# A change to a kernel

A Trainium2 kernel in raw Bass. Each change is traced through the code before it is run; then its result is given, and at the end why.

## The inputs

From the reference program:

~~~python
D_MODEL = 1024
BATCH = 1
SEQ = 256
DEPTH = 1
MIX_WIDTH = D_MODEL
MLSTM_WIDTH = MIX_WIDTH // 2
MLSTM_HEADS = 4
MLSTM_HEAD_DIM = MLSTM_WIDTH // MLSTM_HEADS
MLSTM_CHUNK = 128
MLSTM_M_INIT = -1e30
HYENA_WIDTH = MIX_WIDTH - MLSTM_WIDTH
HYENA_GROUPS = 4
HYENA_GROUP_DIM = HYENA_WIDTH // HYENA_GROUPS
HYENA_ORDER = 2
HYENA_DIRS = 2
HYENA_BANDS = 16
HYENA_EMB_DIM = 1 + 2 * HYENA_BANDS
HYENA_FILTER_HIDDEN = 64
HYENA_WINDOW_SHIFT = 0.05
HYENA_SLOW_DECAY = -math.log(1e-2) / 1.5
HYENA_FAST_DECAY = -math.log(1e-2) / 0.3
SHORT_CONV = 3
N_GATE_COLS = 4 * MLSTM_HEADS
PROJ_COLS = 4 * MLSTM_WIDTH + N_GATE_COLS + (HYENA_ORDER + 1) * HYENA_WIDTH
N_EXPERTS = 16
EC_CAPACITY_FACTOR = 2
EXPERT_FF = 2 * D_MODEL
RMS_EPS = 1e-6
DEPTH_2 = 2
CTX_LEN = 256
GRID_W = 64
HEAD_DIM = 64
NA_HEADS = 6
NA_WIN_ROWS = 8
NA_WIN_COLS = 16
GLA_HEADS = 4
GLA_DK = 32
GLA_DV = 64
GLA_RANK = 16
GLA_GATE_NORM = 16.0
GLA_CHUNK = 64
GQA_Q_HEADS = 6
GQA_KV_HEADS = 2
Q_BLOCK = 128
def setup_inputs(seed=0):
    out = dict(first_inputs(seed))
    for name, value in second_inputs(seed + 1).items():
        if name != "x":
            out[name + "_2"] = value
    return out
def setup_inputs(seed=0):
    import zlib
    import numpy as np
    out = dict(_drawn_inputs(seed))
    spreads = {}
    factors = {'g_mix': 4.938,
     'conv_qk_b': 23.071,
     'mlstm_norm_g': 8.0,
     'hy_freq': 3.54,
     'hyena_norm_g': 5.263,
     'g_ffn': 3.836,
     'g_final': 3.102,
     'ctx_2': 4.089,
     'b_ada_2': 5.517,
     'na_rpb_2': 64.0,
     'gla_wa2_2': 6.03,
     'gla_ba_2': 57.158,
     'gla_norm_w_2': 8.0,
     'gqa_qnorm_w_2': 8.0,
     'gqa_knorm_w_2': 8.0}
    for name, (base, spread) in spreads.items():
        noise = np.random.default_rng([zlib.crc32(name.encode()), seed]).standard_normal(out[name].shape)
        drawn = base * np.exp(spread * noise) if base else spread * noise
        out[name] = jnp.asarray(drawn.astype(out[name].dtype))
    for name, factor in factors.items():
        out[name] = (out[name] * factor).astype(out[name].dtype)
    return out
~~~

## The kernel

This version passes the check below. Parts that the changes do not touch are left out, as marked.

~~~python
from contextlib import ExitStack
import concourse.bass as bass
from concourse import mybir
import numpy as np
ALU = mybir.AluOpType
ACT = mybir.ActivationFunctionType
AX = mybir.AxisListType
F32 = mybir.dt.float32
P = 128
D = 1024
KD = D // P
T = 256
TT = T // P
W = 512
H = 4
NG = 16
NE = 16
CAP = 2 * T // NE
FF = 2 * D
EPS = 1e-6
LN_EPS = 1e-5
NEG = -1e30
SLOT = 4096
RING = 4
ALPHA = 4.0 ** 0.25
NB = 8
TWO_PI = [6.28125, 8117 / 2 ** 22]
# ... lines 28 to 33 left out
COLS = COLS1 + [("c2", 16)] + [(f"{n}_{l}", w) for l in range(2) for n, w in COLS2]
def offsets(parts):
    at, out = 0, {}
    for name, width in parts:
        out[name] = (at, at + width)
        at += width
    return out, at
# ... lines 41 to 46 left out
def tables():
# ... lines 48 to 57 left out
    t["slots"] = np.tile(np.arange(CAP), (P, 1))
    s = np.arange(T, dtype=f8)
    ang = 2 * np.pi * np.outer(s, s) / (2 * T)
    def tiles(a):
        return a.reshape(TT, P, -1).transpose(1, 0, 2).reshape(P, -1)
# ... lines 63 to 82 left out
    t["neg_col"] = np.tile(np.where((c[None] >= c0[:, None]) & (c[None] < c0[:, None] + 16), 0, NEG), (2, 1))
# ... lines 84 to 86 left out
    t["rope_c"], t["rope_s"] = np.tile(np.cos(an).T, (2, 1)), np.tile(np.sin(an).T, (2, 1))
# ... lines 88 to 102 left out
def features():
    t = np.linspace(0.0, 1.0, T, dtype=np.float32)[:, None]
    w = (2.0 * np.pi * np.arange(T, dtype=np.float32)[:, None] / T).astype(np.float32)
    bands = np.linspace(1e-4, 15, 16, dtype=np.float32)[None]
    z = np.concatenate([t, np.cos(bands * w), -np.sin(bands * w)], -1)
    return np.ascontiguousarray(z.T.astype(np.float32))
def build(nc, I, out):
    ctx = ExitStack()
    with ctx:
        def sb(name, shape):
            return ctx.enter_context(nc.sbuf_tensor(name, shape, F32))
        def sem(name):
            return ctx.enter_context(nc.semaphore(name))
# ... lines 116 to 122 left out
        XC = sb("XC", [P, KD, 2 * T])
        xT = XC[:, :, 0:T]
        arena = sb("arena", [P, 28700])
        def at(start, *shape):
            n = int(np.prod(shape))
            v = arena[:, start:start + n]
            if len(shape) == 2:
                v = v.rearrange("p (a b) -> p a b", b=shape[1])
            if len(shape) == 3:
                v = v.rearrange("p (a b c) -> p a b c", b=shape[1], c=shape[2])
            return v
        def pc(name, j=0, n=1):
            a = pcol[name][0] + j
            return par[:, a:a + n]
        def tb(name):
            return tab[:, slice(*tcol[name])]
        ident, ones = tb("ident"), tb("ones")
# ... lines 140 to 143 left out
        def bc(ap, axis, *shape):
            return ap.unsqueeze(axis).to_broadcast([ap.shape[0], *shape])
        E = at(0, 4 * H, T)
        def KS(o, which, n, k=1):
            return at(((2 * o + which) * TT + n) * W, k * W)
        KR, KI = at(4096, 2 * TT, W), at(6144, 2 * TT, W)
        KB = at(8192, 2, W)
        hxp = at(9216, 12, T + 2)
        Y = at(9216, 2 * TT, W)
# ... lines 153 to 174 left out
        G = at(27640, TT, NG)
        LF, AB, LG, FI, AC, MX, EM = (at(27672 + 16 * i, TT, 2, H) for i in range(7))
        MD, MF = at(27784, TT, 2, H), at(27800, TT, 2, H)
# ... lines 178 to 198 left out
        CT = at(11264, 4, T)
# ... lines 200 to 205 left out
        def tb2(name):
            return arena[:, slice(*tcol2[name])]
# ... lines 208 to 214 left out
        U = at(2400, KD, 2 * T)
        ex = at(2400, 2, 2 * T)
        hat = at(3424, 2, 2, T)
        AT = at(4448, 8, T)
        naq, nak, nav = at(6496, 3, 2 * T), at(8032, 3, 2 * T), at(9568, 4, 384)
# ... lines 220 to 222 left out
        HID = at(6496, 22, 2 * T)
        oT = at(17760, KD, 2 * T)
        gsq, S0, grt, ktok = at(17760, 2, 2 * T), at(18784, 2, T), at(20320, 2, 2 * T), at(21344, 4, P)
        grow = at(20320, 5, P)
        WW = at(21856, 42, 64)
        la, B, og, AB2 = at(24544, 2, 2 * T), at(25568, 2, 2 * T), at(26592, 2, 2 * T), at(26592, 2, 2 * T)
        dgt = at(24544, 448)
        sarg, khat, qe = at(27616, 4, T), at(27616, 2, T), at(28128, 2, T)
        Pr, PT = at(24544, 3, 2 * T), at(26080, 2, 4, P)
        mu, rs2, sga = at(24544, 2 * T), at(25056, 2 * T), at(25568, 2, 2 * T)
        ps = [ctx.enter_context(nc.psum_tensor(f"ps{b}", [P, 512], F32)) for b in range(NB)]
# ... lines 234 to 236 left out
        def open_bank(pe, name):
            n = len(place)
            assert name not in place, name
            b, use = place[name] = (n % NB, n // NB)
            if use:
                pe.wait_ge(free[b], use)
            return ps[b]
        def close_bank(ins, name):
            ins.then_inc(full[place[name][0]], 1)
        def read_bank(eng, name):
            b, use = place[name]
            eng.wait_ge(full[b], use + 1)
            return ps[b]
        def chain(eng, own):
            said = {}
            def count(s):
                said[s.name] = said.get(s.name, 0) + 1
                return said[s.name]
            def step(ins, sem=None, frees=None):
                if frees is not None:
                    b, use = place[frees]
                    sem, value = free[b], use + 1
                else:
                    sem = sem or own
                    value = count(sem)
                ins.then_inc(sem, 1)
                eng.wait_ge(sem, value)
            def tell(sem):
                count(sem)
                eng.sem_inc(sem, 1)
# ... lines 267 to 274 left out
        pad_ready, gsq_used, gsqrt_ready = sem("pads_ready"), sem("gqa_squares_used"), sem("gqa_square_roots")
# ... lines 276 to 311 left out
        def cols(w, a, n):
            return w.rearrange("(k p) n -> p k n", p=P)[:, :, a:a + n]
        def rows(w, a, n):
            return w.rearrange("(k p) n -> p k n", p=P)[:, a:a + n, :]
# ... lines 316 to 323 left out
        UNITS = 16
        GROUPS = NE // 4
# ... lines 326 to 330 left out
        def moe_source(kind, u, i):
            e, f = 4 * i + u // 4, 512 * (u % 4)
            if kind == "down":
                return I["w_down"][0, e, f:f + 512, :].rearrange("(k p) n -> p k n", p=P)
            return I["w_" + kind][0, e].rearrange("(k p) n -> p k n", p=P)[:, :, f:f + 512]
        def moe_slot(m):
            n = n_before + m
            v = ring[:, n % RING, :]
            return (v.rearrange("p (a b) -> p a b", b=D if moe[m][0] == "down" else 512), landed[n % RING], n // RING + 1)
        stream += [("expert", None)] * (GROUPS * len(moe))
        for l in range(2):
            wi, wo = I["w_in_2"][l], I["w_out_2"][l]
            stream += [(n + str(l), cols(wi, a, w)) for n, a, w in
                       (("gl_qkv", 1152, 512), ("gl_g", 1664, 288), ("ga_q", 1952, 384), ("ga_kv", 2336, 256),
                        ("na_q", 0, 384), ("na_k", 384, 384), ("na_v", 768, 384))]
            stream += [(f"wo{j}{l}", cols(wo, 512 * j, 512)) for j in range(2)]
            stream += [(f"fi{j}{l}", I["w_ffn_in_2"][l].rearrange("(k p) (h n) -> p k h n", p=P, h=2)[:, :, :, 256 * j:256 * j + 256])
                       for j in range(11)]
            stream += [(f"fo{m}{l}", I["w_ffn_out_2"][l].rearrange("(k p) n -> p k n", p=P)[:, :, P * m:P * m + P]) for m in range(KD)]
        STREAMS = [[0, 1], [0]]
        RUNS = [[0, 1], [2]]
        LEVELS = [256, 128, 64, 32, 16, 8, 4, 2, 1]
# ... lines 353 to 358 left out
        def slot(n, src):
            a = src.shape[1]
            b = int(np.prod(src.shape[2:]))
            return ring[:, n % RING, 0:a * b].rearrange("p (a b) -> p a b", b=b)
# ... lines 363 to 365 left out
        def ada_steps(tiles, rows, turn):
            at_step = [0]
            def take_steps(count=1):
                for _ in range(count):
                    i = at_step[0]
                    at_step[0] += 1
                    assert i <= len(tiles)
                    if i < len(tiles):
                        rows(*tiles[i])
                    if i:
                        turn(*tiles[i - 1])
            return take_steps
        def pe_second(pe, take, release, release_with):
            mm, tr = nc.tensor.matmul, nc.tensor.transpose
            for l in range(2):
                L = str(l)
                nq = (2 - l) * T
                def fm(name, w, c, n, width=P, src=U, kt=KD, modulated=None):
                    b = open_bank(pe, name + L)
                    for k in range(kt):
                        if modulated is not None:
                            pe.wait_ge(u_ready, KD * modulated + k + 1)
                        m = mm(b[0:width, 0:n], w[:, k, c:c + width], src[:, k, 0:n], start=(k == 0), stop=(k == kt - 1))
                    close_bank(m, name + L)
                def tm(name, w, c, width, t, b, o):
                    for k in range(KD):
                        m = mm(b[:, o:o + width], U[:, k, P * t:P * t + P], w[:, k, c:c + width], start=(k == 0), stop=(k == KD - 1))
                    return m
                w = take("gl_qkv" + L)
                fm("gl_q", w, 0, nq, modulated=2 * l)
                fm("gl_k", w, P, 2 * T)
                for t in range(0, 4, 2):
                    b = open_bank(pe, f"gl_v{t}{L}")
                    for i in range(2):
                        m = tm("gl_v", w, 2 * P, T, t + i, b, T * i)
                    close_bank(m, f"gl_v{t}{L}")
                release_with(f"gl_v2{L}")
                w = take("gl_g" + L)
                fm("gl_g0", w, 0, nq)
                fm("gl_g1", w, P, nq)
                fm("gl_lr", w, 2 * P, 2 * T, 32)
                release_with("gl_lr" + L)
                w = take("ga_q" + L)
                for c in range(3):
                    fm(f"ga_q{c}", w, P * c, nq)
                release_with("ga_q2" + L)
                w = take("ga_kv" + L)
                fm("ga_k0", w, 0, 2 * T)
                b = open_bank(pe, "ga_k1" + L)
                for i in range(2):
                    for k in range(KD):
                        m = mm(b[64 * i:64 * i + 64, :], w[:, k, 64 * (1 - i):64 * (1 - i) + 64], U[:, k, :], start=(k == 0), stop=(k == 7))
                close_bank(m, "ga_k1" + L)
                b = open_bank(pe, "ga_v" + L)
                for t in range(4):
                    m = tm("ga_v", w, P, P, t, b, P * t)
                close_bank(m, "ga_v" + L)
                release_with("ga_v" + L)
                for n, width in (("na_q", nq), ("na_k", 2 * T)):
                    w = take(n + L)
                    for c in range(3):
                        fm(f"{n}{c}", w, P * c, width)
                    release_with(f"{n}2{L}")
                w = take("na_v" + L)
                for t in range(4):
                    b = open_bank(pe, f"na_v{t}{L}")
                    close_bank(tm("na_v", w, 0, 384, t, b, 0), f"na_v{t}{L}")
                release_with(f"na_v3{L}")
                pe.wait_ge(proj_ready, l + 1)
                pe.wait_ge(s_tab2, 48)
                for d in range(2):
                    b = open_bank(pe, f"z{d}{L}")
                    close_bank(mm(b[:], wa2[0:32, l, d, :], gllr[0:32, :], start=True, stop=True), f"z{d}{L}")
                for q, chunks in enumerate(((0, 1, 2), (3, 4))):
                    nj = nq // P if q == 0 else 4
                    b = open_bank(pe, f"gn{q}{L}")
                    for i, c in enumerate(chunks):
                        pe.wait_ge(gsq_ready, 5 * l + c + 1)
                        for j in range(nj):
                            m = mm(b[32 * j:32 * j + 32, P * i:P * i + P], halves, gsq[:, c % 2, P * j:P * j + P], start=True, stop=True)
                        if c < 2:
                            m.then_inc(gsq_used, 1)
                    close_bank(m, f"gn{q}{L}")
                for c in range(5):
                    nj = nq // P if c < 3 else 4
                    pe.wait_ge(groot_ready, 2 * l + (1 if c < 3 else 2))
                    b = open_bank(pe, f"gb{c}{L}")
                    for j in range(nj):
                        m = mm(b[:, P * j:P * j + P], spread[0:32 * nj, j, :], grow[0:32 * nj, c, :], start=True, stop=True)
                    close_bank(m, f"gb{c}{L}")
                for c in range(5):
                    pe.wait_ge(gnorm_ready, 5 * l + c + 1)
                    b = open_bank(pe, f"rot{c}{L}")
                    close_bank(mm(b[:, 0:T], tb2("rope_r"), gaq[:, c, 0:T], start=True, stop=True), f"rot{c}{L}")
                pe.wait_ge(khat_ready, l + 1)
                b = open_bank(pe, "kt" + L)
                for d in range(2):
                    for t in range(2):
                        m = tr(b[:, P * (2 * d + t):P * (2 * d + t) + P], khat[:, d, P * t:P * t + P], ident)
                close_bank(m, "kt" + L)
                pe.wait_ge(ktok_ready, l + 1)
                b = open_bank(pe, "S" + L)
                for d in range(2):
                    for t in range(2):
                        m = mm(b[:, T * d:T * d + T], ktok[:, 2 * d + t, :], glv[:, 2 + t, :], start=(t == 0), stop=(t == 1))
                close_bank(m, "S" + L)
                for si, st in enumerate(STREAMS[l]):
                    run = RUNS[l][si]
                    A, Dg = [], []
                    for h in range(4):
                        A.append(open_bank(pe, f"ga{h}{st}{L}"))
                        Dg.append(open_bank(pe, f"gd{h}{st}{L}"))
                    for n, m_ in enumerate(LEVELS):
                        if m_ > 1:
                            pe.wait_ge(lev_ready, 8 * run + n + 1)
                        pairs = []
# ... lines 482 to 492 left out
                        for i, (s0, t0, q, p0, c0) in enumerate(pairs):
                            for h in range(4):
                                hp = slice(32 * h, 32 * h + 32)
                                if m_ > 1:
                                    kh, qh = hat[hp, n % 2, 0, s0:s0 + q], hat[hp, n % 2, 1, t0:t0 + q]
# ... lines 498 to 529 left out
                def scores(n):
                    kind, h, qt = units[n]
                    b = open_bank(pe, f"sc{n}{L}")
                    hp = slice(64 * (h % 2), 64 * (h % 2) + 64)
                    keys = slice(0, 2 * T) if qt < 2 else slice(T, 2 * T)
                    q, k = (naq[hp, h // 2], nak[hp, h // 2]) if kind == "na" else \
                           (gaq[hp, h // 2], gaq[hp, 3 + (h // 3 != h % 2)])
                    biased = kind == "na" and qt < 2
# ... lines 538 to 543 left out
                def turn(n):
                    kind, h, qt = units[n]
                    pe.wait_ge(pn_ready, NU0 * l + n + 1)
                    b = open_bank(pe, f"pt{n}{L}")
                    for k in range(4 if qt < 2 else 2):
                        m = tr(b[:, P * k:P * k + P], Pr[:, n % 3, P * k:P * k + P], ident)
                    close_bank(m, f"pt{n}{L}")
                def values(n):
                    kind, h, qt = units[n]
                    kts = range(4) if qt < 2 else range(2, 4)
                    pe.wait_ge(pt_ready, NU0 * l + n + 1)
                    b = open_bank(pe, f"ov{n}{L}")
                    hp = slice(64 * (h % 2), 64 * (h % 2) + 64)
                    for i, k in enumerate(kts):
                        v = nav[:, k, 64 * h:64 * h + 64] if kind == "na" else gav[:, k, 64 * (h // 3):64 * (h // 3) + 64]
                        m = mm(b[hp, 0:P], v, PT[:, n % 2, i, :], start=(i == 0), stop=(i == len(kts) - 1))
                    close_bank(m, f"ov{n}{L}")
# ... lines 561 to 571 left out
                def mean(r, k):
                    pe.wait_ge(res_ready, KD * (2 * l + r) + k + 1)
                    name = f"lm{r}{L}"
                    b = ps[place[name][0]] if k else open_bank(pe, name)
                    m = mm(b[:, 0:nq], ones, XC[:, k, 0:nq], start=(k == 0), stop=(k == KD - 1))
                    if k == KD - 1:
                        close_bank(m, name)
                def variance(r):
                    b = open_bank(pe, f"lv{r}{L}")
                    for k in range(KD):
                        pe.wait_ge(csq_ready, KD * (2 * l + r) + k + 1)
                        m = mm(b[:, 0:nq], ones, U[:, k, 0:nq], start=(k == 0), stop=(k == KD - 1))
                    close_bank(m, f"lv{r}{L}")
# ... lines 585 to 611 left out
        def _(pe):
            mm = nc.tensor.matmul
            taken = [0]
            def take(name):
                n = taken[0]
                assert stream[n][0] == name, (stream[n][0], name)
                taken[0] += 1
                pe.wait_ge(landed[n % RING], landing[n])
                return slot(n, stream[n][1])
            def release(ins):
                ins.then_inc(drained, 1)
                freed.append((drained, 1 + sum(s is drained for s, _ in freed)))
            def release_with(name):
                b, use = place[name]
                freed.append((full[b], use + 1))
            def fmajor(name, w, j, src, n=256, ktiles=KD):
                b = open_bank(pe, name)
                for i in range(2):
                    for k in range(ktiles):
                        m = mm(b[:, T * i:T * i + T], w[:, k, P * (j + i):P * (j + i) + P], src[:, k, :],
                               start=(k == 0), stop=(k == ktiles - 1))
                close_bank(m, name)
                return m
            def ada_rows(name, j):
                if j == 0 and name == "ada":
                    pe.wait_ge(c_ready, 1)
                if j == 0 and name == "ada0_":
                    pe.wait_ge(c2_ready, 1)
                w = take(f"{name}{j}")
                b = open_bank(pe, f"row_{name}{j}")
                for k in range(KD):
                    g = k % 4
                    m = mm(b[32 * g:32 * g + 32, :], cpad[:, k, :], w[:, k, :], start=(k < 4), stop=(k >= 4))
                close_bank(m, f"row_{name}{j}")
                release_with(f"row_{name}{j}")
            turned = [0]
            def ada_turn(name, j):
                n = 1 if name == "ada" else 2
                turned[0] += 1
                pe.wait_ge(row_ready, turned[0])
                b = open_bank(pe, f"col_{name}{j}")
                for i in range(4):
                    m = mm(b[:, n * i:n * i + n], stages[name][:, j % 2, P * i:P * i + P], tb("pick")[:, 0:n], start=True, stop=True)
                close_bank(m, f"col_{name}{j}")
# ... lines 656 to 691 left out
            def sums(name, src, count):
                pe.wait_ge(sq_ready, count)
                b = open_bank(pe, name)
                for k in range(KD):
                    m = mm(b[:, 0:T], ones, src[:, k, :], start=(k == 0), stop=(k == KD - 1))
                close_bank(m, name)
# ... lines 698 to 854 left out
                def arrive(kind, u):
                    v, s, uses = moe_slot(moe.index((kind, u)))
                    pe.wait_ge(s, i * (16 * len(moe) // RING) + 16 * uses)
                    return v
                def gate_up(u):
                    j = u // 4
                    pe.wait_ge(hid_done, i * UNITS + (u + 1))
                    for kind, bank, done in (("gate", 0, gate_done), ("up", 2, up_done)):
                        w = arrive(kind, u)
                        for k in range(KD):
                            for c in range(4):
                                m = mm(ps[bank + u % 2][32 * c:32 * c + 32, 0:P], xcur[:, k, CAP * j:CAP * j + CAP],
                                       w[:, k, P * c:P * c + P], start=(k == 0), stop=(k == KD - 1))
                        m.then_inc(done, 1)
# ... lines 869 to 899 left out
            def a(out_, in_, f, **kw):
                return nc.scalar.activation(out_, in_, f, **kw)
            def a_rows(name, j):
                b = read_bank(act, f"row_{name}{j}")
                if j >= 2:
                    read_bank(act, f"col_{name}{j - 2}")
                step(a(stages[name][:, j % 2, :], b[:], ACT.Copy), frees=f"row_{name}{j}")
                tell(row_ready)
# ... lines 908 to 927 left out
            def root(name, out_, n, k):
                read_bank(act, name)
                step(a(out_, ps[place[name][0]][:, 0:n], ACT.Sqrt, scale=1.0 / D, bias=tb("eps")), frees=name)
                tell(root_ready)
# ... lines 932 to 985 left out
        def act_moe(act, step, tell, ada2):
            a = nc.scalar.activation
            def root(name):
                b = read_bank(act, name)
                step(a(rs, b[:, 0:T], ACT.Sqrt, scale=1.0 / D, bias=tb("eps")), frees=name)
                tell(root_ready)
# ... lines 992 to 1010 left out
                def silu(u):
                    act.wait_ge(gate_done, i * UNITS + (u + 1))
                    a(sg[:, u % 2, :], ps[u % 2][:, 0:P], ACT.Silu).then_inc(sg_ready, 1)
# ... lines 1014 to 1019 left out
            root("ssf")
        def modulated(dve, step, tell, gain, scale, shift, k, src):
            v = nc.vector
            tt, ts, stt = v.tensor_tensor, v.tensor_scalar, v.scalar_tensor_tensor
# ... lines 1024 to 1037 left out
            def turned(name, j):
                b = read_bank(dve, f"col_{name}{j}")
                if name == "ada":
                    step(tt(mod[:, 4 * j:4 * j + 4], b[:, 0:4], pc("b_ada", 4 * j, 4), ALU.add), frees=f"col_{name}{j}")
                else:
                    l = int(name[3])
                    step(tt(mod2early[:, l, 4 * j:4 * j + 4, :], b[:, 0:8].rearrange("p (j s) -> p j s", s=2),
                            bc(pc(f"b_ada_{l}", 4 * j, 4), 2, 4, 2), ALU.add), frees=f"col_{name}{j}")
# ... lines 1046 to 1099 left out
            def conv(dst, src, wname, bname, m, n):
                step(ts(dst, src[:, 0:T], pc(wname, m), pc(bname, m), ALU.mult, ALU.add))
                for j in (1, 2):
                    step(stt(out=dst, in0=src[:, j:j + T], scalar=pc(wname, n * j + m), in1=dst, op0=ALU.mult, op1=ALU.add))
# ... lines 1104 to 1127 left out
            def diagonals(src):
                for t in range(TT):
                    d8 = T1[:, 1024 * t:1024 * t + 1024].rearrange("p (j x) -> p j x", j=8)
                    s8 = src[:, t].rearrange("p d h -> p (d h)")
                    step(tt(d8, bc(ident, 1, 8, P), bc(s8, 2, 8, P), ALU.mult))
                tell(diag_ready)
# ... lines 1134 to 1252 left out
        def dve_moe(dve, step, tell, ada2):
# ... lines 1254 to 1268 left out
            for j in range(TT):
                for g in range(4):
                    name = f"aff{j}{g}"
                    R = read_bank(dve, name)[:].rearrange("p (e t) -> p e t", e=4)
# ... lines 1273 to 1292 left out
            with dve.Fori(0, GROUPS) as i:
                v.tensor_copy(xcur, xs[:, :, bass.ts(i, P)]).then_inc(xcur_ready, 1)
                for u in range(UNITS):
                    dve.wait_ge(sg_ready, i * UNITS + (u + 1))
# ... lines 1297 to 1301 left out
                for r in range(4):
                    dve.wait_ge(comb_done, i * 4 + (r + 1))
                    for x in range(2):
                        m = 2 * r + x
                        ins = stt(out=xT[:, m, :], in0=ps[7][:, T * x:T * x + T], scalar=mod[:, 40 + m:41 + m], in1=xT[:, m, :],
                                  op0=ALU.mult, op1=ALU.add)
                    ins.then_inc(comb_free, 1)
# ... lines 1309 to 1312 left out
            step(v.tensor_copy(mod2s, mod2early))
            step(ts(A2, mod2s[:, 0, 8:16, :], 1.0, None, ALU.add))
            step(v.tensor_copy(B2, mod2s[:, 0, 0:8, :]))
            for j in range(KD):
                step(stt(out=xT[:, j, :], in0=xT[:, j, :], scalar=pc("g_final", j), in1=rs, op0=ALU.mult, op1=ALU.mult), x3_ready)
        def act_second(act, step, tell):
            a = nc.scalar.activation
            def evac(name, dst, f=ACT.Copy, n=None, width=P, **kw):
                b = read_bank(act, name)
                src = b[0:width, 0:n] if n else b[:]
                if len(dst.shape) == 3:
                    src = src.rearrange("p (a b) -> p a b", a=dst.shape[1])
                step(a(dst, src, f, **kw), frees=name)
            def modulate(k, streams):
                for s in range(streams):
                    r = slice(T * s, T * s + T)
                    step(a(U[:, k, r], XC[:, k, r], ACT.Identity, scale=A2[:, k, s:s + 1], bias=B2[:, k, s:s + 1]))
                tell(u_ready)
            act.wait_ge(s_x, 32)
# ... lines 1332 to 1334 left out
            for l in range(2):
                L = str(l)
                nq = (2 - l) * T
                evac("gl_q" + L, glq[:, 0:nq], n=nq, scale=32 ** -0.5)
                evac("gl_k" + L, glk)
                for t in range(0, 4, 2):
                    evac(f"gl_v{t}{L}", glv[:, t:t + 2, :])
                for c in range(2):
                    evac(f"gl_g{c}{L}", glg[:, c, 0:nq], ACT.Silu, n=nq)
                evac("gl_lr" + L, gllr[0:32, :], n=2 * T, width=32)
                for c in range(3):
                    evac(f"ga_q{c}{L}", gaq[:, c, 0:nq], n=nq)
                for c in range(2):
                    evac(f"ga_k{c}{L}", gaq[:, 3 + c, :])
                evac("ga_v" + L, gav)
                for c in range(3):
                    evac(f"na_q{c}{L}", naq[:, c, 0:nq], n=nq, scale=0.125)
                for c in range(3):
                    evac(f"na_k{c}{L}", nak[:, c, :])
                for t in range(4):
                    evac(f"na_v{t}{L}", nav[:, t, :], n=384)
                tell(proj_ready)
                for d in range(2):
                    evac(f"z{d}{L}", la[:, d, :], ACT.Identity, bias=pc("gla_ba_" + L, d))
                tell(zb_ready)
                def square(c):
                    n = nq if c < 3 else 2 * T
                    step(a(gsq[:, c % 2, 0:n], gaq[:, c, 0:n], ACT.Square), gsq_ready)
                square(0)
                square(1)
                for c in range(5):
                    if c < 2:
                        act.wait_ge(gsq_used, 2 * l + c + 1)
                        square(c + 2)
                    if c == 2:
                        read_bank(act, "gn0" + L)
                        square(4)
                for q, (c, n) in enumerate(((0, 3), (3, 2))):
                    np_ = 32 * (nq // P) if q == 0 else P
                    b = read_bank(act, f"gn{q}{L}")
                    step(a(grow[0:np_, c:c + n, :], b[0:np_, 0:P * n].rearrange("p (c t) -> p c t", c=n), ACT.Sqrt,
                           scale=1 / 64, bias=tb("eps")[0:np_]), frees=f"gn{q}{L}")
                    tell(gsqrt_ready)
                act.wait_ge(abs_ready, l + 1)
                step(a(AB2, AB2, ACT.Exp, scale=-1.0))
                step(a(AB2, AB2, ACT.Ln, bias=1.0), log_ready)
                act.wait_ge(sarg_ready, l + 1)
                step(a(sarg, sarg, ACT.Exp), sexp_ready)
                evac("kt" + L, ktok)
                tell(ktok_ready)
                for si, st in enumerate(STREAMS[l]):
                    run = RUNS[l][si]
                    for n in range(8):
                        act.wait_ge(lev_arg, 8 * run + n + 1)
                        step(a(ex[:, n % 2, :], ex[:, n % 2, :], ACT.Exp), lev_exp)
                    if run:
                        act.wait_ge(og_ready, run)
                    for h in range(4):
                        evac(f"ga{h}{st}{L}", AT[:, 2 * h:2 * h + 2, :])
                        tell(atc_ready)
                act.wait_ge(og_ready, RUNS[l][-1] + 1)
# ... lines 1396 to 1398 left out
                for c in range(2):
                    evac(f"gls{c}{L}", grt[:, c, 0:nq], ACT.Sqrt, n=nq, scale=1 / 64, bias=tb("eps"))
                tell(oroot_ready)
                units = UNITS2[l]
                nu = len(units)
                def soft(n):
                    kind, h, qt = units[n]
                    nk = 2 * T if qt < 2 else T
                    act.wait_ge(nm_ready, NU0 * l + n + 1)
                    b = read_bank(act, f"sc{n}{L}")
                    step(a(Pr[:, n % 3, 0:nk], b[:, 0:nk], ACT.Exp, scale=1.0 if kind == "na" else 0.125,
                           bias=nm[:, n % 4:n % 4 + 1], accum_out=sm[:, n % 4:n % 4 + 1]), frees=f"sc{n}{L}")
                    tell(pe_ready)
                for n in range(2):
# ... lines 1413 to 1420 left out
                def norm_roots(r):
                    evac(f"lm{r}{L}", mu[:, 0:nq], n=nq, scale=1.0 / D)
                    tell(mu_ready)
                    n = 2 * l + r
                    for k in range(KD):
                        act.wait_ge(cen_ready, KD * n + k + 1)
                        step(a(U[:, k, 0:nq], XC[:, k, 0:nq], ACT.Square), csq_ready)
                    evac(f"lv{r}{L}", rs2[:, 0:nq], ACT.Sqrt, n=nq, scale=1.0 / D, bias=tb("ln_eps"))
                    tell(lroot_ready)
                    if n < 3:
# ... lines 1431 to 1434 left out
                for j in range(22):
                    if j >= 2:
                        act.wait_ge(hj_ready, 22 * l + j - 1)
                    evac(f"fa{j}_{L}", sga[:, j % 2, 0:nq], ACT.Silu, n=nq)
                    tell(sga_ready)
                norm_roots(1)
        def dve_second(dve, step, tell):
            v = nc.vector
            tt, ts, stt = v.tensor_tensor, v.tensor_scalar, v.scalar_tensor_tensor
            dve.wait_ge(s_x, 32)
            for l in range(2):
                L = str(l)
                nq = (2 - l) * T
                mod2 = mod2s[:, l]
                if l == 0:
                    for k in range(KD):
                        dve.wait_ge(u_ready, k + 1)
                        step(ts(XC[:, k, :], XC[:, k, :], ALPHA, None, ALU.mult))
                dve.wait_ge(zb_ready, l + 1)
                dve.wait_ge(s_tab2, 48)
                step(stt(out=AB2, in0=la, scalar=-1.0, in1=la, op0=ALU.mult, op1=ALU.max), abs_ready)
                for q, (c, n) in enumerate(((0, 3), (3, 2))):
                    np_ = 32 * (nq // P) if q == 0 else P
                    dve.wait_ge(gsqrt_ready, 2 * l + q + 1)
                    step(v.reciprocal(grow[0:np_, c:c + n, :], grow[0:np_, c:c + n, :]), groot_ready)
                for c in range(5):
                    n = nq if c < 3 else 2 * T
                    b = read_bank(dve, f"gb{c}{L}")
                    w = pc(("qnorm_" if c < 3 else "knorm_") + L)
                    step(stt(out=gaq[:, c, 0:n], in0=gaq[:, c, 0:n], scalar=w, in1=b[:, 0:n], op0=ALU.mult, op1=ALU.mult), frees=f"gb{c}{L}")
                    tell(gnorm_ready)
                for c in range(5):
                    b = read_bank(dve, f"rot{c}{L}")
                    step(tt(rtmp, b[:, 0:T], tb2("rope_s"), ALU.mult), frees=f"rot{c}{L}")
                    x = gaq[:, c, 0:T]
                    step(tt(x, x, tb2("rope_c"), ALU.mult))
                    step(tt(x, x, rtmp, ALU.add))
                tell(rope_ready)
                dve.wait_ge(log_ready, l + 1)
                step(stt(out=la, in0=la, scalar=0.0, in1=AB2, op0=ALU.min, op1=ALU.subtract))
                step(ts(la, la, 1 / 16, None, ALU.mult))
                for d in range(2):
                    for s in range(2):
                        r = slice(T * s, T * s + T)
                        o, i = B[:, d, r], la[:, d, r]
                        if d:
                            o, i = o[:, ::-1], i[:, ::-1]
                        step(v.tensor_tensor_scan(o, ones[:, 0:1].to_broadcast([P, T]), i, 0.0, ALU.mult, ALU.add))
                for d in range(2):
                    last = B[:, d, 2 * T - 1:2 * T] if d == 0 else B[:, d, T:T + 1]
                    step(tt(sarg[:, d, :], last.to_broadcast([P, T]), B[:, d, T:2 * T], ALU.subtract))
                    step(v.tensor_copy(sarg[:, 2 + d, :], B[:, d, 0:T]))
                tell(sarg_ready)
                dve.wait_ge(sexp_ready, l + 1)
                step(tt(khat, khat, bc(glk[:, T:2 * T], 1, 2, T), ALU.mult), khat_ready)
                step(tt(qe, qe, bc(glq[:, 0:T], 1, 2, T), ALU.mult), qe_ready)
                b = read_bank(dve, "S" + L)
                step(tt(S0, b[:].rearrange("p (d x) -> p d x", d=2), bc(tb2("gla_bd"), 1, 2, T), ALU.mult), frees="S" + L)
                for si, st in enumerate(STREAMS[l]):
                    run = RUNS[l][si]
                    b0, b1 = B[:, 0, T * st:T * st + T], B[:, 1, T * st:T * st + T]
                    def args(n):
                        m = LEVELS[n]
                        h = m // 2
                        c, d, ek, eq = (x.rearrange("p (n m) -> p n m", m=m) for x in (b0, b1, ex[:, n % 2, 0:T], ex[:, n % 2, T:2 * T]))
                        mid0, mid1 = (bc(x, 2, T // m, h) for x in (c[:, :, h - 1], d[:, :, h]))
                        step(tt(ek[:, :, 0:h], mid0, c[:, :, 0:h], ALU.subtract))
                        step(tt(ek[:, :, h:m], mid1, d[:, :, h:m], ALU.subtract))
                        step(tt(eq[:, :, 0:h], d[:, :, 0:h], mid1, ALU.subtract))
                        step(tt(eq[:, :, h:m], c[:, :, h:m], mid0, ALU.subtract), lev_arg)
                    for n in range(8):
                        if n >= 2:
                            dve.wait_ge(lev_ready, 8 * run + n - 1)
                        args(n)
                    for h in range(4):
# ... lines 1510 to 1516 left out
                        for j in range(4):
                            q = slice(32 * j, 32 * j + 32)
                            both = at(4448 + 2 * T * h + 32 * j, 2, T + P)[q, :, 0:32]
                            step(v.tensor_copy(both, lr[q]))
# ... lines 1521 to 1530 left out
                for c in range(2):
                    r, o = grt[:, c, 0:nq], og[:, c, 0:nq]
                    step(v.reciprocal(r, r))
                    step(stt(out=o, in0=o, scalar=pc("gla_norm_" + L), in1=r, op0=ALU.mult, op1=ALU.mult))
                    step(tt(oT[:, 3 + c, 0:nq], o, glg[:, c, 0:nq], ALU.mult))
                units = UNITS2[l]
                nu = len(units)
                def largest(n):
                    kind, h, qt = units[n]
                    nk = 2 * T if qt < 2 else T
                    b = read_bank(dve, f"sc{n}{L}")
                    m = nm[:, n % 4:n % 4 + 1]
                    step(v.tensor_reduce(m, b[:, 0:nk], AX.X, ALU.max))
                    step(ts(m, m, -1.0 if kind == "na" else -0.125, None, ALU.mult), nm_ready)
                def output(n):
                    kind, h, qt = units[n]
                    b = read_bank(dve, f"ov{n}{L}")
                    hp = slice(64 * (h % 2), 64 * (h % 2) + 64)
                    step(v.tensor_copy(oT[hp, (0 if kind == "na" else 5) + h // 2, P * qt:P * qt + P], b[hp, 0:P]), frees=f"ov{n}{L}")
                def normed(n):
                    nk = 2 * T if units[n][2] < 2 else T
                    dve.wait_ge(pe_ready, NU0 * l + n + 1)
                    s_ = sm[:, n % 4:n % 4 + 1]
                    step(v.reciprocal(s_, s_))
                    step(ts(Pr[:, n % 3, 0:nk], Pr[:, n % 3, 0:nk], s_, None, ALU.mult), pn_ready)
                largest(0)
                largest(1)
# ... lines 1558 to 1568 left out
                def residual(name, gate):
                    for m in range(KD):
                        b = read_bank(dve, f"{name}{m}_{L}")
                        for s in range(nq // T):
                            r = slice(T * s, T * s + T)
                            step(stt(out=XC[:, m, r], in0=b[:, r], scalar=mod2[:, gate + m, s:s + 1], in1=XC[:, m, r], op0=ALU.mult, op1=ALU.add),
                                 frees=f"{name}{m}_{L}" if s == nq // T - 1 else None)
                        tell(res_ready)
# ... lines 1577 to 1639 left out
        def _(act):
            step, tell = chain(act, act_own)
            act_moe(act, step, tell, act_mixers(act, step, tell))
            act_second(act, step, tell)
        @block.vector
        def _(dve):
            step, tell = chain(dve, dve_own)
            dve_moe(dve, step, tell, dve_mixers(dve, step, tell))
            dve_second(dve, step, tell)
        @block.gpsimd
        def _(pool):
            step, tell = chain(pool, pool_own)
            pool_mixers(pool, step, tell)
            pool_second(pool, step, tell)
        @block.sync
        def _(sp):
# ... lines 1656 to 1662 left out
            def load(n):
                if n >= RING:
                    sp.wait_ge(*freed[n - RING])
                sp.dma_start(slot(n, stream[n][1]), stream[n][1]).then_inc(landed[n % RING], 16)
            for n in range(RING):
                load(n)
            sp.dma_start(bv, I["b_v"].to_broadcast([P, W])).then_inc(s_row, 16)
            sp.dma_start(bg, I["b_gates"].to_broadcast([P, NG])).then_inc(s_row, 16)
            sp.dma_start(wg, cols(w_in, 4 * W, NG)).then_inc(s_row, 16)
            sp.dma_start(wr, cols(I["w_router"][0], 0, NE)).then_inc(s_row, 16)
            for n in range(RING, n_before):
                load(n)
            def load_moe(m, i, ahead=0):
                v, s, _ = moe_slot(m)
                kind, u = moe[m - RING]
                before = (m < RING)
                if ahead or not before:
                    sp.wait_ge(moe_done[kind], i * UNITS + (u + 1))
                sp.dma_start(v, moe_source(*moe[m], i + ahead)).then_inc(s, 16)
# ... lines 1682 to 1716 left out
_DIRECT = ["w_ada", "w_in", "w_out", "hy_w1", "hy_w2", "hy_w3", "hy_deltas", "w_router", "w_gate", "w_up", "w_down",
           "w_ada_2", "w_in_2", "w_out_2", "w_ffn_in_2", "w_ffn_out_2"]
def kernel_arrays(inputs):
    a = {n: np.ascontiguousarray(inputs[n]) for n in _DIRECT}
    def c(x, reps=1):
        x = np.tile(np.asarray(x).reshape(-1), reps)
        return x.reshape(-1, P).T
# ... lines 1724 to 1748 left out
def kernel(**inputs):
    import concourse.bacc as bacc
    from concourse.bass_utils import run_bass_kernel_spmd
    nc = bacc.Bacc("TRN2", target_bir_lowering=False, num_devices=1)
    arrays = kernel_arrays(inputs)
    aps = {n: nc.dram_tensor(f"in_{n}", a.shape, mybir.dt.from_np(a.dtype), kind="ExternalInput").ap()
           for n, a in arrays.items()}
    out = nc.dram_tensor("out", (D, T), F32, kind="ExternalOutput").ap()
    build(nc, aps, out)
    r = run_bass_kernel_spmd(nc, [{f"in_{n}": a for n, a in arrays.items()}], core_ids=[0])
    return np.ascontiguousarray(r.results[0]["out"].T)[None]
~~~

## The check

Each version is built for the chip and then run in the instruction-level simulator with its race detector on. The run must end, and the outputs must be finite and agree with the reference within bounds. A version can fail by a data race, a semaphore race, a deadlock, NaN or inf, wrong values, a read of memory that it has not written, or a refusal by the build. The simulator fills memory that was never written with NaN and refuses most reads of bytes that still belong to an earlier tile.

## Change 1, to the kernel above

~~~diff
--- before.py
+++ after.py
@@ -421,21 +421,15 @@
                     m = tm("ga_v", w, P, P, t, b, P * t)
                 close_bank(m, "ga_v" + L)
                 release_with("ga_v" + L)
-                for n, width in (("na_q", nq), ("na_k", 2 * T)):
-                    w = take(n + L)
-                    for c in range(3):
-                        fm(f"{n}{c}", w, P * c, width)
-                    release_with(f"{n}2{L}")
-                w = take("na_v" + L)
-                for t in range(4):
-                    b = open_bank(pe, f"na_v{t}{L}")
-                    close_bank(tm("na_v", w, 0, 384, t, b, 0), f"na_v{t}{L}")
-                release_with(f"na_v3{L}")
-                pe.wait_ge(proj_ready, l + 1)
+                pe.wait_ge(proj_ready, 2 * l + 1)
                 pe.wait_ge(s_tab2, 48)
                 for d in range(2):
                     b = open_bank(pe, f"z{d}{L}")
                     close_bank(mm(b[:], wa2[0:32, l, d, :], gllr[0:32, :], start=True, stop=True), f"z{d}{L}")
+                w = take("na_q" + L)
+                for c in range(3):
+                    fm(f"na_q{c}", w, P * c, nq)
+                release_with("na_q2" + L)
                 for q, chunks in enumerate(((0, 1, 2), (3, 4))):
                     nj = nq // P if q == 0 else 4
                     b = open_bank(pe, f"gn{q}{L}")
@@ -446,6 +440,9 @@
                         if c < 2:
                             m.then_inc(gsq_used, 1)
                     close_bank(m, f"gn{q}{L}")
+                w = take("na_k" + L)
+                for c in range(2):
+                    fm(f"na_k{c}", w, P * c, 2 * T)
                 for c in range(5):
                     nj = nq // P if c < 3 else 4
                     pe.wait_ge(groot_ready, 2 * l + (1 if c < 3 else 2))
@@ -453,22 +450,34 @@
                     for j in range(nj):
                         m = mm(b[:, P * j:P * j + P], spread[0:32 * nj, j, :], grow[0:32 * nj, c, :], start=True, stop=True)
                     close_bank(m, f"gb{c}{L}")
+                fm("na_k2", w, 2 * P, 2 * T)
+                release_with("na_k2" + L)
                 for c in range(5):
                     pe.wait_ge(gnorm_ready, 5 * l + c + 1)
                     b = open_bank(pe, f"rot{c}{L}")
                     close_bank(mm(b[:, 0:T], tb2("rope_r"), gaq[:, c, 0:T], start=True, stop=True), f"rot{c}{L}")
+                w = take("na_v" + L)
+                def na_values(t):
+                    b = open_bank(pe, f"na_v{t}{L}")
+                    close_bank(tm("na_v", w, 0, 384, t, b, 0), f"na_v{t}{L}")
+                na_values(0)
+                na_values(1)
                 pe.wait_ge(khat_ready, l + 1)
                 b = open_bank(pe, "kt" + L)
                 for d in range(2):
                     for t in range(2):
                         m = tr(b[:, P * (2 * d + t):P * (2 * d + t) + P], khat[:, d, P * t:P * t + P], ident)
                 close_bank(m, "kt" + L)
+                na_values(2)
                 pe.wait_ge(ktok_ready, l + 1)
                 b = open_bank(pe, "S" + L)
                 for d in range(2):
                     for t in range(2):
                         m = mm(b[:, T * d:T * d + T], ktok[:, 2 * d + t, :], glv[:, 2 + t, :], start=(t == 0), stop=(t == 1))
                 close_bank(m, "S" + L)
+                na_values(3)
+                release_with(f"na_v3{L}")
+                pe.wait_ge(proj_ready, 2 * l + 2)
                 for si, st in enumerate(STREAMS[l]):
                     run = RUNS[l][si]
                     A, Dg = [], []
@@ -1342,18 +1351,12 @@
                 for c in range(2):
                     evac(f"gl_g{c}{L}", glg[:, c, 0:nq], ACT.Silu, n=nq)
                 evac("gl_lr" + L, gllr[0:32, :], n=2 * T, width=32)
+                tell(proj_ready)
                 for c in range(3):
                     evac(f"ga_q{c}{L}", gaq[:, c, 0:nq], n=nq)
                 for c in range(2):
                     evac(f"ga_k{c}{L}", gaq[:, 3 + c, :])
                 evac("ga_v" + L, gav)
-                for c in range(3):
-                    evac(f"na_q{c}{L}", naq[:, c, 0:nq], n=nq, scale=0.125)
-                for c in range(3):
-                    evac(f"na_k{c}{L}", nak[:, c, :])
-                for t in range(4):
-                    evac(f"na_v{t}{L}", nav[:, t, :], n=384)
-                tell(proj_ready)
                 for d in range(2):
                     evac(f"z{d}{L}", la[:, d, :], ACT.Identity, bias=pc("gla_ba_" + L, d))
                 tell(zb_ready)
@@ -1362,26 +1365,34 @@
                     step(a(gsq[:, c % 2, 0:n], gaq[:, c, 0:n], ACT.Square), gsq_ready)
                 square(0)
                 square(1)
-                for c in range(5):
-                    if c < 2:
-                        act.wait_ge(gsq_used, 2 * l + c + 1)
-                        square(c + 2)
-                    if c == 2:
+                evac("na_q0" + L, naq[:, 0, 0:nq], n=nq, scale=0.125)
+                act.wait_ge(abs_ready, l + 1)
+                step(a(AB2, AB2, ACT.Exp, scale=-1.0))
+                step(a(AB2, AB2, ACT.Ln, bias=1.0), log_ready)
+                for c in (1, 2):
+                    evac(f"na_q{c}{L}", naq[:, c, 0:nq], n=nq, scale=0.125)
+                for c in range(2, 5):
+                    if c < 4:
+                        act.wait_ge(gsq_used, 2 * l + c - 1)
+                    else:
                         read_bank(act, "gn0" + L)
-                        square(4)
+                    square(c)
                 for q, (c, n) in enumerate(((0, 3), (3, 2))):
                     np_ = 32 * (nq // P) if q == 0 else P
                     b = read_bank(act, f"gn{q}{L}")
                     step(a(grow[0:np_, c:c + n, :], b[0:np_, 0:P * n].rearrange("p (c t) -> p c t", c=n), ACT.Sqrt,
                            scale=1 / 64, bias=tb("eps")[0:np_]), frees=f"gn{q}{L}")
                     tell(gsqrt_ready)
-                act.wait_ge(abs_ready, l + 1)
-                step(a(AB2, AB2, ACT.Exp, scale=-1.0))
-                step(a(AB2, AB2, ACT.Ln, bias=1.0), log_ready)
                 act.wait_ge(sarg_ready, l + 1)
                 step(a(sarg, sarg, ACT.Exp), sexp_ready)
-                evac("kt" + L, ktok)
-                tell(ktok_ready)
+                for c in range(3):
+                    evac(f"na_k{c}{L}", nak[:, c, :])
+                for t in range(4):
+                    if t == 2:
+                        evac("kt" + L, ktok)
+                        tell(ktok_ready)
+                    evac(f"na_v{t}{L}", nav[:, t, :], n=384)
+                tell(proj_ready)
                 for si, st in enumerate(STREAMS[l]):
                     run = RUNS[l][si]
                     for n in range(8):
@@ -1453,6 +1464,21 @@
                 dve.wait_ge(zb_ready, l + 1)
                 dve.wait_ge(s_tab2, 48)
                 step(stt(out=AB2, in0=la, scalar=-1.0, in1=la, op0=ALU.mult, op1=ALU.max), abs_ready)
+                dve.wait_ge(log_ready, l + 1)
+                step(stt(out=la, in0=la, scalar=0.0, in1=AB2, op0=ALU.min, op1=ALU.subtract))
+                step(ts(la, la, 1 / 16, None, ALU.mult))
+                for d in range(2):
+                    for s in range(2):
+                        r = slice(T * s, T * s + T)
+                        o, i = B[:, d, r], la[:, d, r]
+                        if d:
+                            o, i = o[:, ::-1], i[:, ::-1]
+                        step(v.tensor_tensor_scan(o, ones[:, 0:1].to_broadcast([P, T]), i, 0.0, ALU.mult, ALU.add))
+                for d in range(2):
+                    last = B[:, d, 2 * T - 1:2 * T] if d == 0 else B[:, d, T:T + 1]
+                    step(tt(sarg[:, d, :], last.to_broadcast([P, T]), B[:, d, T:2 * T], ALU.subtract))
+                    step(v.tensor_copy(sarg[:, 2 + d, :], B[:, d, 0:T]))
+                tell(sarg_ready)
                 for q, (c, n) in enumerate(((0, 3), (3, 2))):
                     np_ = 32 * (nq // P) if q == 0 else P
                     dve.wait_ge(gsqrt_ready, 2 * l + q + 1)
@@ -1470,21 +1496,6 @@
                     step(tt(x, x, tb2("rope_c"), ALU.mult))
                     step(tt(x, x, rtmp, ALU.add))
                 tell(rope_ready)
-                dve.wait_ge(log_ready, l + 1)
-                step(stt(out=la, in0=la, scalar=0.0, in1=AB2, op0=ALU.min, op1=ALU.subtract))
-                step(ts(la, la, 1 / 16, None, ALU.mult))
-                for d in range(2):
-                    for s in range(2):
-                        r = slice(T * s, T * s + T)
-                        o, i = B[:, d, r], la[:, d, r]
-                        if d:
-                            o, i = o[:, ::-1], i[:, ::-1]
-                        step(v.tensor_tensor_scan(o, ones[:, 0:1].to_broadcast([P, T]), i, 0.0, ALU.mult, ALU.add))
-                for d in range(2):
-                    last = B[:, d, 2 * T - 1:2 * T] if d == 0 else B[:, d, T:T + 1]
-                    step(tt(sarg[:, d, :], last.to_broadcast([P, T]), B[:, d, T:2 * T], ALU.subtract))
-                    step(v.tensor_copy(sarg[:, 2 + d, :], B[:, d, 0:T]))
-                tell(sarg_ready)
                 dve.wait_ge(sexp_ready, l + 1)
                 step(tt(khat, khat, bc(glk[:, T:2 * T], 1, 2, T), ALU.mult), khat_ready)
                 step(tt(qe, qe, bc(glq[:, 0:T], 1, 2, T), ALU.mult), qe_ready)
~~~

### Trace

1. The hunks, in order.
 - PE hunk 1: the na_q, na_k and na_v projections leave their place. The wait becomes `proj_ready, 2 * l + 1`, z0/z1 follow, then na_q.
 - PE hunk 2: na_k0 and na_k1 go after gn1.
 - PE hunk 3: na_k2 goes after gb4. na_v0 and na_v1 go after rot4, na_v2 after kt, na_v3 after S, followed by a wait `proj_ready, 2 * l + 2`. All of them read `U` and a ring slot.
 - ACT hunk 1: `tell(proj_ready)` moves to after gl_lr; the na evacuations are removed there.
 - ACT hunk 2: na_q0 is evacuated, then AB2 Exp/Ln, then na_q1/2, then the remaining squares. After the sarg Exp come na_k, na_v0/1, kt, na_v2/3 and a second `tell(proj_ready)`.
 - DVE hunks: the la, scan and sarg block moves ahead of the grow reciprocals.

2. Ring order. Does the stream still match? It lists gl_qkv, gl_g, ga_q, ga_kv, na_q, na_k, na_v. The takes keep that order, and so do the `release_with` calls (na_q2, na_k2, na_v3), so `freed[n - RING]` still names the right slot. The assertion `stream[n][0] == name` holds.

3. proj_ready counts. There are two tells per layer: 1 and 2 in layer 0, 3 and 4 in layer 1. The PE waits for 2l+1 and 2l+2, giving 1, 2, 3, 4. z needs gllr, which is evacuated with a completion wait just before the first tell. Whether pool_second waits on proj_ready cannot be told, as it is left out.

4. Banks. Each open waits for the release of the bank opened eight opens before.
 - With ga_q0 numbered 0, the sequence is ga_q0-2, ga_k0, ga_k1, ga_v, z0, z1 (0 to 7), na_q0-2 (8 to 10), gn0, gn1 (11, 12), na_k0, na_k1 (13, 14), gb0-4 (15 to 19), na_k2 (20), rot0-4 (21 to 25), na_v0, na_v1 (26, 27), kt (28), na_v2 (29), S (30), na_v3 (31).
 - gb1 needs na_q0 freed, rot0 needs na_k0, kt needs na_k2, S needs rot1, and na_v3 needs rot2.
 - A new bank therefore waits for an evacuation by ACT or DVE, and step 5 checks that the orders of the engines agree.

5. Is there a cycle?
 - ACT after square(1) evacuates na_q0, whose matmuls need only freed ga banks. It then waits for abs_ready, which DVE gives after zb_ready, already told. It gives log_ready, then na_q1/2.
 - square(2) waits for gsq_used 2l+1, which the PE gives inside gn0 at c=0. gn0 then waits for gsq_ready 5l+3 from square(2). square(3) needs gsq_used 2l+2 from c=1. square(4) needs gn0 full. No circle.
 - DVE needs log_ready (given before the roots), tells sarg_ready, then waits for gsqrt_ready. ACT gives both gsqrt tells before waiting for sarg_ready.
 - ACT then evacuates na_k0 and na_k1, which rot0 and rot1 need. na_k2 comes after gb4, which needs groot from DVE.
 - ACT takes na_v0, na_v1, kt, na_v2, na_v3; the PE opens them in that same order, with S between. kt needs khat, from DVE after rope and sexp. All progress; deadlock is closed.

6. The moved DVE block. Are its inputs ready? It reads la (z evacuated, zb_ready) and AB2 (log_ready), and writes B at 25568 to 26592 and sarg at 27616 to 28640. The grow (20320 to 20960) and gsq (17760 to 18784) ranges do not meet these. On DVE each `step` waits for its own completion, so the scan to sarg order holds.

7. naq, nak and nav lie at 6496 to 11104, outside the ranges of la, B, AB2, sarg, gsq and grow. The later score units follow the PE's wait for 2l+2, so the new evacuations precede those reads.

8. The late reads of `U`. `U = at(2400, KD, 2 * T)` covers 2400 to 6496. `ex = at(2400, 2, 2 * T)` covers 2400 to 3424, `hat` 3424 to 4448 and `AT` 4448 to 6496. All three lie on top of U. Formerly every projection was complete and evacuated before the single proj_ready tell, so U was dead before z was even computed. Now na_v reads U as late as na_values(3). What orders the first write of ex after it?

9. ACT's use of ex: `act.wait_ge(lev_arg, ...)` stands after the na_v3 evacuation on ACT, so ACT itself touches ex only after `read_bank(act, "na_v3")`. That access is closed.

10. DVE's use of ex. DVE runs khat, qe, `b = read_bank(dve, "S" + L)`, S0, and then for si = 0 the loop `for n in range(8)`. The wait `lev_ready` applies only for `n >= 2`, so args(0) and args(1) start with no wait beyond that on S. The lines between S0 and args(0) are all printed, and none of them waits for proj_ready or na_v3.

11. What the S wait proves. The PE order is na_values(2), the ktok wait, the S matmuls, `close_bank(m, "S" + L)`, then `na_values(3)`. The Trainium skill on the tensor engine states that matmuls start and complete in program order, so S full covers na_v2 and everything before it. na_v3 is issued after S, and its matmuls are covered by nothing that DVE waits on.

12. Do the bytes overlap? na_values(3) calls `tm(..., t=3)`, reading `U[:, k, 384:512]`. For k=0 these are arena columns 2784 to 2912; for k=1, 3296 to 3424. args(0) writes eq as `ex[:, 0, T:2T]`, columns 2656 to 2912, and args(1) writes eq at 3168 to 3424. The overlap is 128 columns in each case, on all 128 partitions.

13. Could the reverse dependency order them? na_v3's bank is freed by rot2's DVE read, done long before args. The PE's wait for 2l+2 stands after na_values(3) and restrains only the PE. The trip through ACT (na_v3 full, evacuation, tell) reaches DVE only through waits that come later than args(0) and args(1): lev_ready for n = 2 at the earliest. In layer 1 the single stream has run = 2 and args(0) again follows the S read directly, so the same pair is open.

14. Timing: S0 over 512 columns and the two ek writes delay DVE's first eq write, so the k=0 read may often win. This is speed, not ordering, and the detector needs a semaphore path. If DVE wins, na_v3 takes level arguments in place of U.

15. Weighing. Order of takes, counts, banks and the cycle check all close. The unordered pair is PE's read of U in na_values(3) against DVE's writes of ex in args(0) and args(1), present in layer 0 on every schedule as a missing order. Left-out Pool code cannot order it, because DVE has no wait there to use. The forecast is a data race in SBUF.

Verdict before the run: it fails with a data race (chance of passing: 4 in 100).

### Result

The version failed with a data race.

~~~text
RaceCondition: Single-core race (core 0)
WRITE(arena) without proper synchronization with prior op READ(arena) which is PE instruction #5946, but this WRITE is only synchronized with PE instructions through #5945.
Prior Instruction I-3030 :  PE Matmult wait:S[free6]>=26 out=[dt.float32@ps6_set:[[512, 128], [1, 384]]] in=[dt.float32@ring_set+12288:[[16384, 128], [1, 384]], dt.float32@arena_set+2784:[[28700, 128], [1, 128]]] start_tensor_calc=True stop_tensor_calc=False tile_size=(128, 128) tile_position=(0, 0) 
Current Instruction I-9996 : DVE TensorTensor wait:S[dve_step]>=304 out=[dt.float32@arena_set+2784:[[28700, 128], [1, 128]]] in=[dt.float32@arena_set+25696:[[28700, 128], [1, 128]], dt.float32@arena_set+25695:[[28700, 128], [256, 1], [0, 128]]] op=AluOpType.subtract  update:S[level_arguments]++1
~~~

## Trying a fix

Steps 11 to 13 found this fault. PE #5946 is `I-3030`, the k = 0 `na_values(3)` matmul reading `arena_set+2784`; DVE `I-9996`, from `args(0)`, writes those 128 columns. #5945 is the last `S` matmul. A repair must make DVE wait for the `na_v3` bank to be full.

~~~diff
--- before.py
+++ after.py
@@ -1502,4 +1502,5 @@
                 b = read_bank(dve, "S" + L)
                 step(tt(S0, b[:].rearrange("p (d x) -> p d x", d=2), bc(tb2("gla_bd"), 1, 2, T), ALU.mult), frees="S" + L)
+                read_bank(dve, "na_v3" + L)
                 for si, st in enumerate(STREAMS[l]):
                     run = RUNS[l][si]
~~~

The full count of `na_v3` comes from its last matmul, so every read of `U` precedes `args(0)` in both layers. No count changes. `na_values(3)` needs only the `rot2` release, which DVE has already given, so no cycle forms. ACT reaches `ex` and `AT` after evacuating `na_v3`. The remaining risk is left-out Pool code that waits on `proj_ready`, or an `rtmp` placed over `sarg`, either of which the first fault could hide. Chance of passing: 84 in 100.

The patched version passed the check.

The run confirms that the wait closes the race and that no second fault shows in the simulator; the patched version was not run on a chip. It cures the fault in both layers. It gives up the overlap of `na_values(3)` with `args(0)` and `args(1)`, while S0 still runs before the wait. A DVE wait on `na_v3` is not the only possible repair, though the try says that a repair must make one: issuing `na_values(3)` before the `S` matmuls would make the wait on `S` cover its reads. That form was not run. The forecast's Pool and `rtmp` risks were guesses at left-out lines.

## Why change 1 failed

The rule that decides the case is that a write needs an ordering after an earlier read of the same bytes by another engine. It comes from the message. The Trainium overview says that engines synchronise only through semaphores, so the missing order is real on a chip: if DVE writes first, tile 3 of `nav` is built partly from level arguments.

Before the change, PE waited for the one `tell(proj_ready)`, after every projection's evacuation, before z. DVE's `zb_ready` wait therefore came after all of that layer's projection reads of `U`.

The trace in hindsight. The trace's forecast was right, and by the real cause: steps 8 to 12 find that U and `ex` share bytes and that the S wait stops short of `na_values(3)`. Step 14 is loose where it sets "DVE's first eq write" against the k=0 read. The first eq write covers 2656 to 2784, which na_v3 does not read; the collision is the second, after two ek writes and one eq write. Step 14's "may often win" is a guess. Step 13's route through `lev_ready` rests partly on left-out lines. The patched version's pass settles the doubts on deadlock and on the moved DVE block for the simulator.

To carry over. When matmuls are moved later past a wait that another engine used to rely on, list every buffer laid over their operands and check that each overwrite is ordered after the last moved matmul that reads the same bytes. A wait on an earlier matmul in the queue does not give that order.
